# A change to a kernel

A Trainium2 kernel in raw Bass. Each change is traced through the code before it is run; then its result is given, and at the end why.

## The inputs

From the reference program:

~~~python
D_MODEL = 1024
BATCH = 1
SEQ = 1024
DEPTH = 1
DEC_BATCH = 8
DEC_SEQ = 8
PAST_LEN = 4096
PAGE_SIZE = 128
N_META = 16
MLA_HEADS = 8
MLA_Q_RANK = 256
MLA_KV_RANK = 128
MLA_NOPE = 64
MLA_ROPE = 32
MLA_V = 64
MLA_WIDTH = MLA_HEADS * MLA_V
MLA_SCALE = (MLA_NOPE + MLA_ROPE) ** -0.5
ROPE_THETA = 10000.0
Q_BLOCK = 128
HG_HEADS = 4
HG_DK = 128
HG_DV = 128
HG_WIDTH = HG_HEADS * HG_DV
HG_CHUNK = 64
N_EXPERTS = 64
TOP_K = 8
D_EXPERT = 256
D_SHARED = 256
ROUTED_SCALE = 2.5
MOE_BLOCK = 128
NORM_EPS = 1e-6
ALPHA = (2.0 * DEPTH) ** 0.25
BETA = (8.0 * DEPTH) ** -0.25
IN_SPLITS = (MLA_Q_RANK, MLA_KV_RANK, MLA_ROPE, HG_HEADS * HG_DK, HG_HEADS * HG_DK,
             HG_WIDTH, HG_WIDTH, D_MODEL, D_MODEL)
D_IN = MLA_Q_RANK + MLA_KV_RANK + MLA_ROPE + 2 * HG_HEADS * HG_DK + 2 * HG_WIDTH + 2 * D_MODEL
kernel_name = 'hybrid_mla_hgrn2_moe_step'
~~~

The reference program's inputs, by name, type and shape:

~~~text
x_prompt: float32 [1, 1024, 1024]
x_sample: float32 [8, 8, 1024]
cache_mla_ckv: float32 [1, 320, 128, 128]
cache_mla_krope: float32 [1, 320, 128, 32]
state_hgrn: float32 [1, 8, 4, 128, 128]
page_table: int32 [8, 32]
meta_tokens: float32 [16, 1024]
hg_lb_logits: float32 [2, 512]
w_in: float32 [1, 1024, 4512]
q_norm: float32 [1, 256]
kv_norm: float32 [1, 128]
w_uq: float32 [1, 256, 768]
w_uk: float32 [1, 128, 8, 64]
w_uv: float32 [1, 128, 8, 64]
hg_norm: float32 [1, 128]
w_br_mla: float32 [1, 512, 1024]
w_br_hg: float32 [1, 512, 1024]
w_out: float32 [1, 1024, 1024]
ln1_g: float32 [1, 1024]
ln1_b: float32 [1, 1024]
router_w: float32 [1, 1024, 64]
router_bias: float32 [1, 64]
w_exp_gate: float32 [1, 64, 1024, 256]
w_exp_up: float32 [1, 64, 1024, 256]
w_exp_down: float32 [1, 64, 256, 1024]
w_sh_gate: float32 [1, 1024, 256]
w_sh_up: float32 [1, 1024, 256]
w_sh_down: float32 [1, 256, 1024]
ln2_g: float32 [1, 1024]
ln2_b: float32 [1, 1024]
~~~

## The kernel

This version passes the check below. Parts that the changes do not touch are left out, as marked.

~~~python
import concourse.bass as bass
from concourse import mybir
from contextlib import ExitStack
import numpy as np
F32 = mybir.dt.float32
F32R = mybir.dt.float32r
BF16 = mybir.dt.bfloat16
I32 = mybir.dt.int32
ALU = mybir.AluOpType
ACT = mybir.ActivationFunctionType
AX = mybir.AxisListType
DM, SEQ, N_META, SAMPLES, NEW, PAST, PAGE = 1024, 1024, 16, 8, 8, 4096, 128
HEADS, NOPE, ROPE, VDIM, QRANK, CKV = 8, 64, 32, 64, 256, 128
HGH, HGD = 4, 128
EXPERTS, TOPK, DEXP = 64, 8, 256
# ... lines 16 to 19 left out
NEG = -1e30
TP = N_META + SEQ
TS = SAMPLES * NEW
T = TP + TS
NT = -(-T // 128)
LAST = T - 128 * (NT - 1)
# ... lines 26 to 28 left out
KD = DM // 128
C_Q, C_KV, C_KR = 0, QRANK, QRANK + CKV
C_HQ = C_KR + ROPE
C_HF = C_HQ + HGH * HGD
# ... lines 33 to 37 left out
CAP = 160
MAIN, REST = 128, CAP - 128
LAYERS = -(-(T - CAP) // REST)
SLOTS = EXPERTS * (CAP + REST * (LAYERS + 1))
MINIS = 256
# ... lines 43 to 46 left out
        self.tensor, self.words, self.at = tensor, words, 0
    def take(self, *shape):
        n = int(np.prod(shape))
        v = self.tensor[:, self.at:self.at + n]
        self.at += n
        assert self.at <= self.words, (self.at, self.words)
        if len(shape) == 2:
            v = v.rearrange("p (a b) -> p a b", a=shape[0])
        if len(shape) == 3:
            v = v.rearrange("p (a b c) -> p a b c", a=shape[0], b=shape[1])
        if len(shape) == 4:
            v = v.rearrange("p (a b c d) -> p a b c d", a=shape[0], b=shape[1], c=shape[2])
        return v
class Steps:
    def __init__(self, eng, sem):
        self.eng, self.sem, self.n = eng, sem, 0
# ... lines 63 to 68 left out
    def link(self, ins):
        self.did(ins)
        self.settle()
def stage_latents(nc, S, I, O):
    arena, split, PS = S.arena, S.split, S.psum
# ... lines 74 to 93 left out
    sem = S.sem
# ... lines 95 to 118 left out
    def cols(n):
# ... lines 120 to 150 left out
        for dst, src in ((cosT, I["c_cos"]), (sinT, I["c_sin"]),
                         (gq, I["q_norm"][0].rearrange("(j p) -> p j", p=128)),
                         (gkv, I["kv_norm"].rearrange("a p -> p a")),
                         (S.wuk, I["w_uk"][0].rearrange("c h n -> c (h n)")),
                         (S.wuv, I["w_uv"][0].rearrange("c h v -> c (h v)")),
                         (wq.rearrange("p j n -> p (j n)"), I["w_uq"])):
# ... lines 157 to 159 left out
    def _(pe):
# ... lines 161 to 173 left out
        for t, (kind, n, a) in enumerate(order):
# ... lines 175 to 198 left out
            elif kind == "rows":
                pe.wait_ge(c_ready, 9)
                pe.wait_ge(kr_ready, NCH)
                dst, w, first, m, p = row_banks[a]
                src = S.ckvT if w == CKV else S.krT[0:ROPE]
# ... lines 204 to 214 left out
    def _(act):
# ... lines 216 to 228 left out
        for t, (kind, n, a) in enumerate(order):
# ... lines 230 to 250 left out
            elif kind == "qn":
                act.mul(S.qh[0:NOPE, 2 * a, cols(n)], out[0:NOPE], SCALE)
                act.mul(S.qh[0:NOPE, 2 * a + 1, cols(n)], out[NOPE:2 * NOPE], SCALE).then_inc(act_free, 1)
            elif kind == "lat":
                act.copy(S.qlat[:, 4 * a:4 * a + 4].rearrange("p h t -> p (h t)"), out[:, 0:4 * LAST]).then_inc(act_free, 1)
            elif kind == "rows":
                dst, w, first, m, p = row_banks[a]
                act.copy(dst[0:p, first:first + m], bank(t)[0:p, 0:w * m].rearrange("p (i c) -> p i c", c=w)).then_inc(act_free, 1)
    @block.vector
    def _(dve):
        own = Steps(dve, dve_own)
# ... lines 262 to 275 left out
        for t, (kind, n, a) in enumerate(order):
# ... lines 277 to 280 left out
            if kind == "kr":
# ... lines 282 to 285 left out
                dve.tensor_tensor(rb[0:ROPE], out[ROPE:2 * ROPE], sinT[ROPE:2 * ROPE, cols(n)], ALU.mult).then_inc(dve_free, 1)
# ... lines 287 to 289 left out
                dve.sem_inc(kr_ready, 1)
            elif kind == "nq":
                dve.tensor_scalar(rstd[:, 0], out, 1.0 / QRANK, EPS, ALU.mult, ALU.add).then_inc(dve_free, 1)
            elif kind == "nkv":
                dve.tensor_scalar(rstd[:, 1], out, 1.0 / CKV, EPS, ALU.mult, ALU.add).then_inc(dve_free, 1)
                dve.wait_ge(rooted, n + 1)
                own.link(dve.reciprocal(rstd, rstd))
                for d, g, r in ((cqT[:, 0], gq[:, 0:1], 0), (cqT[:, 1], gq[:, 1:2], 0), (S.ckvT, gkv[:, 0:1], 1)):
                    dve.scalar_tensor_tensor(d[:, cols(n)], d[:, cols(n)], g, rstd[:, r], ALU.mult, ALU.mult).then_inc(c_ready, 1)
                dve.wait_ge(c_ready, 3 * n + 3)
            elif kind == "rope":
                dve.scalar_tensor_tensor(ra, out, SCALE, cosT[:, cols(n)], ALU.mult, ALU.mult).then_inc(dve_free, 1)
            elif kind == "ropes":
                dve.scalar_tensor_tensor(rb, out, SCALE, sinT[:, cols(n)], ALU.mult, ALU.mult).then_inc(dve_free, 1)
                await_free(dve, t)
                for j in range(4):
                    r = slice(ROPE * j, ROPE * (j + 1))
                    own.did(dve.tensor_tensor(S.qh[NOPE:NOPE + ROPE, 4 * a + j, cols(n)], ra[r], rb[r], ALU.add))
                own.settle()
    S.close(block)
def stage_prompt_attention(nc, S, I, O):
    arena, PS, sem = S.arena, S.psum, S.sem
    mark = arena.at
    QT = NT - 1
    kh = arena.take(HEADS, 128 * QT)
    vr = arena.take(QT, HEADS * VDIM)
# ... lines 316 to 328 stand in the diff
    for w, (p, i, e) in enumerate(UNITS):
        n = 1 if i < 4 else 2
        at.append(turn % 4)
        waits_for.append(max((x for x in last_in[turn % 4:turn % 4 + n] if x is not None), default=None))
# ... lines 333 to 344 left out
    for step in range(2, U + 4):
# ... lines 346 to 355 left out
    def await_copy(eng, name):
        done = sum(1 for other, n in number.items() if n <= number[name] and engine_of[other] == engine_of[name])
        eng.wait_ge(copied_act if engine_of[name] == "A" else copied_dve, done)
    def await_bank(eng, name):
        if number[name] >= 3:
            await_copy(eng, next(other for other, n in number.items() if n == number[name] - 3))
    def span(w):
        return 128 * (UNITS[w][1] + 1)
    def scores_of(w):
        return PS[:, at[w]:at[w] + len(parts(w))].rearrange("p b c -> p (b c)")[:, 0:span(w)]
    block = S.block()
    @block.sync
    def _(sp):
        sp.dma_start(causal, I["c_causal"]).then_inc(setup, 16)
# ... lines 370 to 372 left out
        for dst, dsts, src in ((O[2], O[5], S.ckv_rows), (O[3], O[6], S.kr_rows)):
            sp.dma_start(v(dst)[0:full].rearrange("(i p) c -> p i c", p=128), src[:, 0:NT - 1]).then_inc(kv_out, 16)
            sp.dma_start(v(dst)[full:TP], src[0:TAIL, NT - 1]).then_inc(kv_out, 16)
            sp.dma_start(w(dsts), src[TAIL:LAST, NT - 1]).then_inc(kv_out, 16)
# ... lines 377 to 383 left out
        own = Steps(pool, picked)
# ... lines 385 to 403 left out
    def _(pe):
# ... lines 405 to 413 left out
        def scores(w):
            p, i, e = UNITS[w]
            h = 2 * p + e
            if w % 16 == 0:
                await_copy(pe, ("k", p, 0))
# ... lines 419 to 436 stand in the diff
            for c in parts(w):
                name = ("p", w, c)
                await_bank(pe, name)
                for j in range(4 * c, min(4 * c + 4, UNITS[w][1] + 1)):
                    ins = pe.transpose(PS[:, bank(name), 128 * (j % 4):128 * (j % 4 + 1)], probs[:, w % 4, 128 * j:128 * (j + 1)], S.ident)
                ins.then_inc(staged, 1)
        def values(m):
            p, i, _ = UNITS[2 * m]
# ... lines 445 to 460 left out
        for step in range(U + 4):
# ... lines 462 to 474 left out
    def take_keys(eng, copy, p, c):
        name = ("k", p, c)
        eng.wait_ge(staged, number[name] + 1)
        copy(kh[0:NOPE, 2 * p, 512 * c:512 * (c + 1)], PS[0:NOPE, bank(name)])
        copy(kh[0:NOPE, 2 * p + 1, 512 * c:512 * (c + 1)], PS[NOPE:2 * NOPE, bank(name)]).then_inc(copied_act if c == 0 else copied_dve, 1)
    def take_values(eng, copy, i, done):
        name = ("v", i)
        eng.wait_ge(staged, number[name] + 1)
        copy(vr[:, i], PS[:, bank(name)]).then_inc(done, 1)
    def take_probs(eng, copy, w, c, done):
        name = ("p", w, c)
        eng.wait_ge(staged, number[name] + 1)
# ... lines 487 to 489 left out
    def _(act):
# ... lines 491 to 493 left out
        for step in range(U + 4):
            if step < U:
                act.wait_ge(max_ready, step + 1)
                act.activation(probs[:, step % 4, 0:span(step)], scores_of(step), ACT.Exp, bias=nmax[:, step:step + 1],
                               accum_out=sums[:, step:step + 1]).then_inc(exp_done, 1)
# ... lines 499 to 509 left out
    def _(dve):
# ... lines 511 to 514 left out
            dve.tensor_scalar(probs[:, w % 4, 0:span(w)], probs[:, w % 4, 0:span(w)], sums[:, w:w + 1], None, ALU.mult).then_inc(normed, 1)
        def take_out(m):
            p, i, _ = UNITS[2 * m]
            dve.wait_ge(o_full, m + 1)
            dve.tensor_copy(S.mlaT[:, p, 128 * i:128 * (i + 1)], PS[:, 6, 0:128]).then_inc(o_copied, 1)
# ... lines 520 to 529 stand in the diff
                    take_values(dve, dve.tensor_copy, i, copied_dve)
            if 1 <= step < U + 1:
                invert(step - 1)
            if 2 <= step < U + 2:
                w = step - 2
# ... lines 535 to 539 left out
            if step >= 5 and step % 2:
                take_out((step - 5) // 2)
    S.close(block)
    arena.at = mark
def stage_sample_attention(nc, S, I, O):
    arena, PS, sem = S.arena, S.psum, S.sem
# ... lines 546 to 549 left out
    REST = LAST
# ... lines 551 to 566 left out
    index_ready, consts, pages_in, bf_ready, qr_ready = (sem("s_" + n) for n in ("index", "consts", "pages", "bf", "qr"))
    past_in = [[sem(f"s_past{a}{e}") for e in range(2)] for a in range(2)]
    tail_full, rest_full, tail_maxed, rest_maxed, tail_exp, rest_exp = (sem("s_" + n) for n in ("tlf", "rsf", "tlm", "rsm", "tle", "rse"))
# ... lines 570 to 596 left out
    def await_copy(eng, name):
        done = sum(1 for other, n in number.items() if n <= number[name] and engine_of[other] == engine_of[name])
        eng.wait_ge(copied_act if engine_of[name] == "A" else copied_dve, done)
    def await_bank(eng, name):
        if number[name] >= 3:
            await_copy(eng, next(other for other, n in number.items() if n == number[name] - 3))
    def take_unit(eng, copy, name, dst, src):
        eng.wait_ge(turned, number[name] + 1)
        copy(dst, src).then_inc(copied_act if engine_of[name] == "A" else copied_dve, 1)
# ... lines 606 to 623 left out
        S.inputs_in = [S.keep(f"h_r{q}") for q in range(3)]
        for q, src in enumerate((I["w_rows"][:, 0:KD * 128], I["x_tiles"][0], I["w_rows"][:, KD * 128:2 * KD * 128])):
# ... lines 626 to 822 left out
        own = Steps(dve, own_s)
# ... lines 824 to 896 left out
    arena.at = mark
def stage_recurrence_inputs(nc, S, I, O):
    arena, split, PS, sem = S.arena, S.split, S.psum, S.sem
# ... lines 900 to 927 left out
    def _(sp):
        for q, (kind, p) in enumerate(pieces):
# ... lines 930 to 935 left out
            if kind == "x":
                src = I["x_tiles"][p]
            elif p < 8:
                src = I["w_rows"][:, KD * 128 * p:KD * 128 * (p + 1)]
            else:
                src = I["w_cols"][p - 5]
            sp.dma_start(raw[:, q % RING], src).then_inc(raw_in[q % RING], 16)
    @block.tensor
    def _(pe):
        for g in range(2):
            for i in range(NT):
                u = NT * g + i
                if u >= 4:
                    first = u - 4
# ... lines 950 to 963 left out
        for g in range(GROUPS):
# ... lines 965 to 969 left out
            cols = w[:, g % 4].rearrange("p s (k n) -> p s k n", k=KD)
# ... lines 971 to 1024 left out
        own = Steps(dve, own_s)
# ... lines 1026 to 1060 left out
def stage_recurrence(nc, S, I, O):
    arena, PS, sem = S.arena, S.psum, S.sem
# ... lines 1063 to 1095 left out
    S.state_out, S.merge_in = state_out, [S.keep(f"m_r{j}") for j in range(3)]
# ... lines 1097 to 1141 left out
    def _(pe):
# ... lines 1143 to 1187 left out
        def outputs(c):
# ... lines 1189 to 1196 left out
            for h in range(HGH):
                cols = slice(128 * h, 128 * (h + 1))
# ... lines 1199 to 1202 left out
            for h in range(HGH):
                cols = slice(128 * h, 128 * (h + 1))
# ... lines 1205 to 1248 left out
        for h in range(HGH):
            cols = slice(128 * h, 128 * (h + 1))
# ... lines 1251 to 1254 left out
        for b in range(NB):
# ... lines 1256 to 1258 left out
            for h in range(HGH):
                cols = slice(128 * h, 128 * (h + 1))
# ... lines 1261 to 1264 left out
    def _(act):
        def bring(c, n=128):
            p, b = c // 2, c % 2
            cols = slice(128 * c, 128 * c + n)
# ... lines 1269 to 1345 left out
        own = Steps(dve, partial)
# ... lines 1347 to 1465 left out
    arena.at = mark
def stage_merge(nc, S, I, O):
    arena, split, PS, sem = S.arena, S.split, S.psum, S.sem
    HI, LO = 0, 1
    BR, RING, WR = 4, 3, 3
    J = 2 * KD
    GATE, WORDS = KD * 128, (KD + BR) * 128
# ... lines 1473 to 1481 left out
    S.wout_in = sem("m_wout")
# ... lines 1483 to 1510 left out
    def _(sp):
        for q, piece in enumerate(pieces):
# ... lines 1513 to 1517 left out
            if kind == "x":
                n, ks = halves(a)
                src = I["x_cols"][n][:, ks]
            else:
                j, cut = a % J, span(kind)
                src = I["w_merge"][j // 2][:, WORDS * (j % 2) + cut.start:WORDS * (j % 2) + cut.stop]
# ... lines 1524 to 1660 left out
def stage_route(nc, S, I, O):
    arena, PS, sem = S.arena, S.psum, S.sem
# ... lines 1663 to 1679 left out
    before, before_b = arena.take(128), arena.take(64).bitcast(BF16)
    ones_b = arena.take(64).bitcast(BF16)
    over = arena.take(2, EXPERTS)
    ob, row0, cols = arena.take(EXPERTS), arena.take(2, EXPERTS), arena.take(2, 8)
    mini_cols = arena.take(4)
    evens, pair_row = arena.take(MINIS // 2), arena.take(MINIS // 2)
    w_in, c_in, bf_ready = sem("o_w"), sem("o_c"), sem("o_bf")
# ... lines 1687 to 1700 left out
    xg_zero, quartered, X = sem("d_xz"), sem("d_qt"), S.X
    y_out = X.stored
# ... lines 1703 to 1741 left out
    def _(pool):
# ... lines 1743 to 1757 left out
        for n in range(2):
# ... lines 1759 to 1761 left out
            for hf, (dst, src, last_row) in enumerate(((X.xg, S.x1_dram, T - 1), (X.xg_rest, X.x1_quarters, 4 * T - 1))):
                pool.indirect_dma_start(out=dst[:, n], out_offset=None, in_=src,
                                        in_offset=bass.IndirectOffsetOnAxis(ap=X.gi[:, n, 2 * hf:2 * hf + 1].bitcast(I32), axis=0),
                                        bounds_check=last_row, oob_is_err=False).then_inc(X.xg_in[n], 16)
# ... lines 1766 to 1907 left out
    def _(dve):
        own = Steps(dve, own_s)
# ... lines 1910 to 1920 left out
        def norm(i):
# ... lines 1922 to 1925 left out
            dve.scalar_tensor_tensor(y, x[0:r, s], ALPHA, PS[0:r, 2 * s:2 * s + 2].rearrange("p b c -> p (b c)"),
                                     ALU.mult, ALU.add).then_inc(sum_ready, 1)
# ... lines 1928 to 1931 left out
            dve.tensor_scalar(mv[0:r, s, 1:2], mv[0:r, s, 1:2], EPS, None, ALU.add).then_inc(var_ready, 1)
# ... lines 1933 to 1936 left out
            dve.tensor_tensor(y, y, gb[0:r, 1], ALU.add).then_inc(x1_ready, 1)
# ... lines 1938 to 1993 left out
        for z in range(2):
            m = pid[:, z:z + 1]
            own.did(dve.scalar_tensor_tensor(row0[:, 0], ob, m, one, ALU.is_le, ALU.mult, accum_out=cols[:, z, 0:1]))
            own.link(dve.scalar_tensor_tensor(row0[:, 1], ob, m, n_over, ALU.is_le, ALU.mult, accum_out=cols[:, z, 1:2]))
            own.did(dve.tensor_scalar(mini_cols[:, z:z + 1], cols[:, z, 0:1], float(EXPERTS - 1), None, ALU.min))
            own.did(dve.tensor_scalar(cols[:, z, 2:3], cols[:, z, 0:1], EXPERTS - 0.5, 1000.0, ALU.is_gt, ALU.mult))
            own.link(dve.tensor_tensor(cols[:, z, 3:4], m, cols[:, z, 1:2], ALU.subtract))
            own.link(dve.tensor_tensor(cols[:, z, 3:4], cols[:, z, 3:4], cols[:, z, 2:3], ALU.add))
            ins = dve.tensor_scalar(mini_cols[:, 2 + z:3 + z], cols[:, z, 3:4], float(LAYERS), None, ALU.min)
            if z == 0:
                own.link(ins)
# ... lines 2005 to 2011 stand in the diff
        own.link(dve.tensor_copy(X.blocks_i[0:1].rearrange("p a m -> p (a m)"), PS[0:1, 7, 0:2 * MINIS]))
        shared_hidden(1)
        def quarters():
            dve.wait_ge(X.ent_in, 16 * 5)
            for q in range(4):
                v = X.ent_rest[REST * q:REST * (q + 1), :, 0].bitcast(I32)
                dve.tensor_scalar(v, v, 4.0, float(q), ALU.mult, ALU.add).then_inc(quartered, 1)
        for i in range(NT):
# ... lines 2020 to 2023 left out
            if i >= 3:
                dve.wait_ge(y_out[i % 3], 16 * (i // 3))
            dve.scalar_tensor_tensor(y[0:r, i % 3], S.x1[i][0:r], ALPHA, PS[0:r, 2 * (i % 4):2 * (i % 4) + 2].rearrange("p b c -> p (b c)"),
                                     ALU.mult, ALU.add).then_inc(y_ready, 1)
    S.close(block)
    arena.at = mark
class ExpertBuffers:
    def __init__(self, S, mla, hq, mix):
# ... lines 2032 to 2034 left out
        entries = 2 * EXPERTS
# ... lines 2036 to 2039 left out
        at = T2 + 4 * DM
        self.ent_main = mix[:, at:at + entries].rearrange("p (n w) -> p n w", w=2)
        self.picks = Arena(mix[:, at + entries:FREE], FREE - at - entries)
        self.y = mix[:, FREE:FREE + 2 * DM].rearrange("p (s n) -> p s n", s=2)
        self.y_rest = mix[:, FREE + 2 * DM:FREE + 2 * DM + DM // 2].rearrange("p (s n) -> p s n", s=2)
        at = FREE + 5 * DM
        d0 = mix[:, at:at + 2 * DM]
        self.ent_rest = mix[:, at + 2 * DM:at + 2 * DM + entries].rearrange("p (n w) -> p n w", w=2)
        self.x_rest = self.small.take(2, 4, REST)
        self.raw = [[g0, u0, d0], [g1, u1, d1]]
# ... lines 2050 to 2056 stand in the diff
        self.ent_in, self.gi_ready = S.keep("e_en"), S.keep("e_gi")
        self.x1_quarters = S.x1_dram.rearrange("t (q c) -> (t q) c", q=4)
        self.y_quarters = S.y_dram.rearrange("t (q c) -> (t q) c", q=4)
        self.stored = [S.keep(f"d_yo{j}") for j in range(3)]
def stage_experts(nc, S, I, O):
    split, PS, sem, X = S.split, S.psum, S.sem, S.X
    raw, xg, xg_rest, y, y_rest, x_rest, ent_main, ent_rest, gi, wi, si = X.raw, X.xg, X.xg_rest, X.y, X.y_rest, X.x_rest, X.ent_main, X.ent_rest, X.gi, X.wi, X.si
    sg, h = X.small.take(DEXP), X.small.take(DEXP)
    sg_rest, up_rest, h_rest = (X.small.take(128) for _ in range(3))
    hT_rest = X.small.take(2, REST)
# ... lines 2067 to 2072 left out
    y_out, y_free = ([sem(f"e_{n}{s}") for s in range(2)] for n in ("yo", "yf"))
    si_ready, passed = sem("e_si"), sem("e_ps")
    rounded, parted = ([sem(f"e_{n}{j}") for j in range(3)] for n in ("hi", "lo"))
    xr_full, xr_rounded, xr_parted = sem("e_xrf"), sem("e_xrh"), [sem("e_xrl0"), sem("e_xrl1")]
    main_full, rest_full, sig_ready, gated, h_made = (sem("e_" + n) for n in ("gm", "gr", "sg", "gg", "hm"))
    hT_full, hr_rounded, hr_parted = sem("e_ht"), sem("e_hrh"), sem("e_hrl")
    part_full, part_copied = sem("e_pf"), sem("e_pc")
    xrest_full, xrest_copied = sem("e_xef"), sem("e_xec")
    XBANK, MBANK, RBANK, DBANK, EBANK, HBANK = (0, 1), 2, 3, (4, 5), 6, 7
    HI, LO = 0, 1
# ... lines 2083 to 2094 stand in the diff
        return wdr if j == DOWN else wr[:, s, j]
    def half(v, r):
        return v[:, 4 * r:4 * r + 4]
    def turned(r):
        return PS[:, XBANK[r]].rearrange("p (k t) -> p k t", k=4)
    def turned_rest():
        return PS[:, EBANK, 256:512]
# ... lines 2102 to 2105 left out
    def _(sp):
        def weights(s, j, e):
            name = ("w_exp_gate", "w_exp_up", "w_exp_down")[j]
            src = I[name][bass.ds(e, 1)].rearrange("a p n -> p (a n)")
            sp.dma_start(raw[s][j], src).then_inc(raw_in[j][s], 16)
        for j in (GATE, UP):
            sp.wait_ge(parted[j], 1)
        with sp.Fori(0, LASTP) as it:
            for s in range(2):
                n = 2 * it + s
                sp.wait_ge(rest_full, n + 1)
                weights(s, GATE, n + 2)
# ... lines 2118 to 2136 stand in the diff
                sp.wait_ge(mini_copied, m + 1)
                weights(s, DOWN, e)
    @block.gpsimd
    def _(pool):
        def pick(dst, s, at, sem, count):
            pool.tensor_copy(dst[:, s, 0:2].bitcast(I32), ent_main[:, bass.ds(at, 1)].rearrange("p a w -> p (a w)").bitcast(I32)).then_inc(sem, 1)
            pool.tensor_copy(dst[:, s, 2:4].bitcast(I32), ent_rest[:, bass.ds(at, 1)].rearrange("p a w -> p (a w)").bitcast(I32)).then_inc(sem, 1)
            pool.wait_ge(sem, count)
            pool.sem_inc(passed, 1)
        def gather(s, turn, at):
            n = 2 * turn + s
            pick(gi, s, at, gi_ready, 2 * n + 2)
            for hf, (dst, src, last_row) in enumerate(((xg, S.x1_dram, T - 1), (xg_rest, X.x1_quarters, 4 * T - 1))):
                pool.indirect_dma_start(out=dst[:, s], out_offset=None, in_=src,
                                        in_offset=bass.IndirectOffsetOnAxis(ap=gi[:, s, 2 * hf:2 * hf + 1].bitcast(I32), axis=0),
                                        bounds_check=last_row, oob_is_err=False).then_inc(xg_in[s], 16)
# ... lines 2153 to 2158 stand in the diff
                pool.wait_ge(y_out[1 - s], 32 * (turn + s))
            pool.sem_inc(y_free[1 - s], 1)
            pick(si, s, at, si_ready, 2 * n + 2)
            pool.wait_ge(part_copied, 3 * n + 6)
            pool.sem_inc(passed, 1)
            for hf, (dst, src, last_row) in enumerate(((S.y_dram, y, T - 1), (X.y_quarters, y_rest, 4 * T - 1))):
                pool.indirect_dma_start(out=dst, in_=src[:, s], in_offset=None, compute_op=ALU.add,
                                        out_offset=bass.IndirectOffsetOnAxis(ap=si[:, s, 2 * hf:2 * hf + 1].bitcast(I32), axis=0),
                                        bounds_check=last_row, oob_is_err=False).then_inc(y_out[s], 16)
        def body(it, gathers, ends, first=False):
            for s in range(2):
                n = 2 * it + s
                if not ends:
                    pool.wait_ge(h_made, 2 * n + 2)
                    pool.sem_inc(passed, 1)
                    factors(*ahead(s, it, 2), n + 2)
                if s < gathers:
                    pool.wait_ge(xr_full, 2 * (n + 2))
                    pool.sem_inc(passed, 1)
                    gather(*ahead(s, it, 3), n + 3)
                scatter(s, it, n, first)
        for j in range(3):
            pool.wait_ge(X.stored[j], 16 * 3)
        pool.sem_inc(y_free[0], 1)
        pool.wait_ge(xr_full, 2)
        gather(0, 1, 2)
        body(0, 2, False, first=True)
# ... lines 2186 to 2211 stand in the diff
            n = 2 * turn_ + s
            if r == 0:
                pe.wait_ge(xg_in[s], 32 * (turn_ + 1))
            if not first:
# ... lines 2216 to 2218 left out
            for j in range(4):
                k = 4 * r + j
                ins = pe.transpose(PS[:, XBANK[r], 128 * j:128 * (j + 1)], xg[:, s, 128 * k:128 * (k + 1)], S.ident)
            ins.then_inc(xr_full, 1)
        def turn_rest(s, turn_):
            for c in range(2):
                ins = pe.transpose(PS[:, EBANK, 256 + 128 * c:256 + 128 * (c + 1)], xg_rest[:, s, 128 * c:128 * (c + 1)], S.ident)
            ins.then_inc(xrest_full, 1)
        def rest_products(s):
# ... lines 2228 to 2233 left out
            ins.then_inc(rest_full, 1)
        def gate_up(s, turn_, first=False):
            n = 2 * turn_ + s
            pe.wait_ge(xrest_copied, n + 1)
# ... lines 2238 to 2254 left out
        def turn_h(s, turn_):
            pe.wait_ge(h_made, 2 * (2 * turn_ + s) + 2)
            for f in range(2):
                pe.transpose(PS[:, HBANK, MAIN * f:MAIN * (f + 1)], h[:, 128 * f:128 * (f + 1)], S.ident)
            pe.transpose(PS[:, HBANK, 2 * MAIN:2 * MAIN + 2 * REST], h_rest[0:2 * REST], S.ident[0:2 * REST, 0:2 * REST]).then_inc(hT_full, 1)
        def down(s, turn_, c):
            n = 2 * turn_ + s
            if c == 0:
                pe.wait_ge(parted[DOWN], n + 1)
# ... lines 2264 to 2278 left out
        def down_rest(s, turn_, following):
            n = 2 * turn_ + s
            pe.wait_ge(part_copied, 3 * n + 3)
            if following:
                pe.wait_ge(xrest_copied, n + 3)
            down_rest_products(s).then_inc(part_full, 1)
        def body(it, ends):
            for s in range(2):
                one, two = ahead(s, it, 1), ahead(s, it, 2)
                if not (ends and s):
                    gate_up(*one)
                if not ends:
                    turn(*two, 0, before=2 * it + s)
                    turn_rest(*two)
                    turn(*two, 1)
                down(s, it, 0)
                down(s, it, 1)
                down_rest(s, it, not ends)
                if not (ends and s):
                    turn_h(*one)
        def first_turns(s):
            turn(s, 0, 0, first=(s == 0))
            turn_rest(s, 0)
            turn(s, 0, 1, first=(s == 0))
        first_turns(0)
        gate_up(0, 0, first=True)
        first_turns(1)
        turn_h(0, 0)
# ... lines 2307 to 2328 stand in the diff
    def _(act):
        def round_weights(s, turn_, j):
            act.wait_ge(raw_in[j][s], 16 * (turn_ + 1))
            act.copy(parts(s, j)[:, HI], raw[s][j]).then_inc(rounded[j], 1)
# ... lines 2333 to 2335 left out
        def gate_rest():
            act.activation(sg_rest[0:2 * REST], PS[0:2 * REST, RBANK, 0:128], ACT.Sigmoid)
            act.copy(up_rest[0:2 * REST], PS[2 * REST:4 * REST, RBANK, 0:128]).then_inc(sig_ready, 1)
        def sigmoid_rest(s, turn_):
            act.wait_ge(rest_full, 2 * turn_ + s + 1)
# ... lines 2341 to 2350 left out
        def part_rest(s, turn_):
            act.wait_ge(part_full, 3 * (2 * turn_ + s) + 3)
            act.copy(y_rest[:, s], PS[:, EBANK, 0:256]).then_inc(part_copied, 1)
        def body(it, ends):
            for s in range(2):
                one, two = ahead(s, it, 1), ahead(s, it, 2)
                if not ends:
                    round_weights(*two, GATE)
                if not (ends and s):
                    sigmoid_rest(*one)
                if not ends:
                    round_weights(*two, UP)
                if not (ends and s):
                    sigmoid_main(*one)
                if not ends:
                    round_half(*two, 0)
                    round_half(*two, 1)
                act.wait_ge(y_free[s], it + 1)
                part(s, it, 0)
                part(s, it, 1)
                part_rest(s, it)
                if ends:
                    act.copy(spare[:, 4 + s:5 + s], S.ident[:, 0:1]).then_inc(mini_copied, 1)
                if not (ends and s):
                    round_weights(*one, DOWN)
                    round_h(*one)
        for j in range(3):
            act.copy(spare[:, j:j + 1], S.ident[:, 0:1]).then_inc(part_copied, 1)
# ... lines 2379 to 2390 left out
        with act.Fori(0, LASTP) as it:
            body(it, False)
        body(LASTP, True)
        pairs = mini_pairs(act)
        with act.Fori(0, pairs) as it:
            for s in range(2):
# ... lines 2397 to 2403 stand in the diff
    def _(dve):
        def part_weights(s, turn_, j):
            dve.wait_ge(rounded[j], 2 * turn_ + s + 1)
            dve.tensor_tensor(parts(s, j)[:, LO], raw[s][j], parts(s, j)[:, HI].bitcast(F32), ALU.subtract).then_inc(parted[j], 1)
# ... lines 2408 to 2410 left out
        def copy_rest(s, turn_):
            dve.wait_ge(xrest_full, 2 * turn_ + s + 1)
            dve.tensor_copy(x_rest.rearrange("p c q r -> p (c q r)"), turned_rest()).then_inc(xrest_copied, 1)
        def hidden_rest(s, turn_):
# ... lines 2415 to 2417 left out
            dve.tensor_tensor(sg_rest[0:p], sg_rest[0:p], PS[0:p, RBANK, 0:128], ALU.mult).then_inc(gated, 1)
            dve.wait_ge(gated, 2 * n + 1)
            dve.scalar_tensor_tensor(h_rest[0:p], sg_rest[0:p], wi[0:p, s, 1:2], up_rest[0:p], ALU.mult, ALU.mult).then_inc(h_made, 1)
        def hidden_main(s, turn_):
# ... lines 2422 to 2425 left out
            dve.scalar_tensor_tensor(h, sg, wi[:, s, 0:1], PS[:, MBANK, DEXP:2 * DEXP], ALU.mult, ALU.mult).then_inc(h_made, 1)
# ... lines 2427 to 2430 left out
        def body(it, ends):
            for s in range(2):
                one, two = ahead(s, it, 1), ahead(s, it, 2)
                if not ends:
                    part_weights(*two, GATE)
                if not (ends and s):
                    hidden_rest(*one)
                if not ends:
                    part_weights(*two, UP)
                if not (ends and s):
                    hidden_main(*one)
                if not ends:
                    copy_rest(*two)
                    part_half(*two, 0)
                    part_half(*two, 1)
                if not (ends and s):
                    part_weights(*one, DOWN)
                    part_h(*one)
# ... lines 2449 to 2453 left out
        part_weights(0, 0, UP)
        hidden_rest(0, 0)
        part_weights(1, 0, GATE)
        part_weights(1, 0, UP)
        part_weights(0, 0, DOWN)
        hidden_main(0, 0)
        copy_rest(1, 0)
        part_half(1, 0, 0)
        part_half(1, 0, 1)
        part_h(0, 0)
# ... lines 2464 to 2484 stand in the diff
def stage_out(nc, S, I, O):
    arena, PS, sem = S.arena, S.psum, S.sem
    mark = arena.at
    y = arena.take(NT, DM)
# ... lines 2489 to 2526 left out
    def _(pool):
        pool.wait_ge(gb_in, 32)
        for i in range(NT - 1):
            r = rows(i)
            pool.wait_ge(scaled, i + 1)
            pool.tensor_tensor(y[0:r, i], y[0:r, i], gb[0:r, 1], ALU.add).then_inc(done, 1)
    @block.vector
    def _(dve):
        own = Steps(dve, own_s)
        def moments(i):
# ... lines 2537 to 2541 left out
            dve.tensor_scalar(mv[0:r, i, 1:2], mv[0:r, i, 1:2], EPS, None, ALU.add).then_inc(var_ready, 1)
# ... lines 2543 to 2563 left out
    arena.at = mark
# ... lines 2565 to 2568 left out
        self.psum = ctx.enter_context(nc.psum_tensor("banks", [128, 8, 512], F32))
# ... lines 2570 to 2572 left out
    def sem(self, name):
        self.sems.append(self.nc.alloc_semaphore(name))
        return self.sems[-1]
# ... lines 2576 to 2581 left out
        arena = Arena(part.enter_context(self.nc.sbuf_tensor(name, [128, words], kind)), words)
# ... lines 2583 to 2603 left out
def build(nc, I, O):
    with ExitStack() as ctx:
        S = State(nc, ctx)
        S.ident = S.base.take(128)
        S.ident_b = S.base.take(64).bitcast(BF16)
        S.pairs_i = S.base.take(2).bitcast(I32)
        mla = S.space("mla", 4 * T).tensor
        S.mlaT = mla[:, :].rearrange("p (a t) -> p a t", a=4)
        S.early = mla[:, :]
        S.raw = S.space("raw", RAW).tensor[:, :]
        a = S.space("keys", HEADS * VDIM + 2 * T + NT * CKV + 10 * 128)
        S.wuv = a.take(HEADS * VDIM)
        S.ckvT, S.krT = a.take(T), a.take(T)
        S.ckv_rows = a.take(NT, CKV)
        S.qs_c, S.qs_r = a.take(4, 128), a.take(4, 128)
        S.qt_c, S.qt_r = a.take(128), a.take(128)
        a = S.space("queries", HEADS * (T + LAST + NOPE) + NT * ROPE)
        S.qh = a.take(HEADS, T)
        S.qlat = a.take(HEADS, LAST)
        S.wuk = a.take(HEADS * NOPE)
        S.kr_rows = a.take(NT, ROPE)
        S.split = S.space("latents_split", 4 * KD * CH + 6 * KD * 128 + 4 * KD * ROPE, F32R)
        S.arena = S.space("latents_rest")
        stage_latents(nc, S, I, O)
        S.shut(4)
        S.arena = S.space("prompt")
        stage_prompt_attention(nc, S, I, O)
        S.shut(3)
        S.arena = S.space("sample")
# ... lines 2633 to 2636 left out
        S.hq = hq[:, :].rearrange("p (h t) -> p h t", h=HGH)
        hg = S.space("hg", HGH * T + NT * 1024 + 512)
        S.hf = hg.take(HGH, T)
        S.hrows = hg.take(NT, 1024)
        S.gain_b = hg.take(512)
        S.split = S.space("inputs_split", 2 * KD * T + 8 * KD * 128, F32R)
        S.arena = S.space("inputs_rest")
        stage_recurrence_inputs(nc, S, I, O)
        S.shut(4)
        S.arena = S.space("recurrence")
        stage_recurrence(nc, S, I, O)
        S.shut(3)
        S.table = nc.dram_tensor("slot_table", [SLOTS, 2], I32).ap()
        S.x1_dram = nc.dram_tensor("x1_rows", [T, DM], F32).ap()
        S.y_dram = nc.dram_tensor("y_rows", [T, DM], F32).ap()
        mix = S.space("mix", KD * T + KD * DM)
        S.merged = mix.take(KD, T)
        S.wout = mix.take(KD, DM)
        S.split = S.space("merge_split", 2 * KD * CH + 16 * CH + 6 * (KD + 4) * 128, F32R)
        S.arena = S.space("merge_rest")
        stage_merge(nc, S, I, O)
        S.shut(4)
        S.split = S.space("mix_split", MIX_SPLIT * (2 * DM + 4 * 128), F32R)
        a = S.arena = S.space("route")
        S.xT = a.take(KD, T)
        x1 = a.take(NT - 3, DM)
        S.x1 = [S.raw[:, DM * i:DM * (i + 1)] if i < 3 else x1[:, i - 3] for i in range(NT)]
        S.x_pair, S.gain_bias = (mla[:, 2 * DM * j:2 * DM * (j + 1)].rearrange("p (a n) -> p a n", a=2) for j in range(2))
        S.w_shared = hq[:, 0:2 * KD * DEXP].rearrange("p (j k n) -> p j k n", j=2, k=KD)
        S.X = ExpertBuffers(S, mla, hq, mix.tensor)
# ... lines 2667 to 2669 left out
        S.split = S.space("split", SPLIT, F32R)
        stage_experts(nc, S, I, O)
        S.shut(0)
        S.arena = S.space("out")
        stage_out(nc, S, I, O)
def constants():
# ... lines 2676 to 2681 left out
    causal = np.where(k[None, :] <= k[:, None], 0.0, NEG).astype(np.float32)
# ... lines 2683 to 2695 left out
    table = np.zeros((SLOTS, 2), np.int32)
# ... lines 2697 to 2710 left out
def kernel(**inputs):
# ... lines 2712 to 2714 left out
    arrays, I = {}, {}
# ... lines 2716 to 2732 left out
    first = [C_Q, C_Q + 128, C_KV] + [c + 128 * h for h in range(HGH) for c in (C_HQ, C_HF)]
# ... lines 2734 to 2752 left out
        I[name] = nc.dram_tensor(f"in_{name}", a.shape, mybir.dt.from_np(a.dtype), kind="ExternalInput").ap()
# ... lines 2754 to 2757 left out
~~~

## The check

Each version is built for the chip and then run in the instruction-level simulator with its race detector on. The run must end, and the outputs must be finite and agree with the reference within bounds. A version can fail by a data race, a semaphore race, a deadlock, NaN or inf, wrong values, a read of memory that it has not written, or a refusal by the build. The simulator fills memory that was never written with NaN and refuses most reads of bytes that still belong to an earlier tile.

## Change 1, to the kernel above

~~~diff
--- before.py
+++ after.py
@@ -316,13 +316,13 @@
     probs = arena.take(4, 128 * QT)
     pT = arena.take(4, 128 * QT)
     causal = arena.take(128)
-    causal_b = arena.take(64).bitcast(BF16)
     UNITS = [(p, i, e) for p in range(HEADS // 2) for i in (7, 0, 6, 1, 5, 2, 4, 3) for e in range(2)]
     U = len(UNITS)
     sums, nmax = arena.take(U), arena.take(U)
     setup, bf_ready, kr_ready, kv_out = sem("a_setup"), sem("a_bf"), sem("a_kr"), sem("a_out")
     s_full, max_ready, exp_done, rinv_ready, normed = sem("a_s"), sem("a_max"), sem("a_e"), sem("a_ri"), sem("a_nm")
     staged, copied_act, copied_dve = sem("a_st"), sem("a_cpa"), sem("a_cpd")
+    masked = sem("a_mk")
     o_full, o_copied, picked = sem("a_of"), sem("a_oc"), sem("a_pick")
     K = NOPE + ROPE
     at, last_in, waits_for, turn = [], [None] * 4, [], 0
@@ -419,18 +419,12 @@
                 await_copy(pe, ("k", p, 1))
             if w % 16 < 2:
                 pe.wait_ge(kr_ready, h + 1)
-            if w == 0:
-                pe.wait_ge(bf_ready, 2)
             if waits_for[w] is not None:
                 pe.wait_ge(exp_done, waits_for[w] + 1)
             for c in parts(w):
                 n = min(512, span(w) - 512 * c)
-                diag = i // 4 == c
                 ins = pe.matmul(PS[:, at[w] + c, 0:n], S.qh[0:K, h, 128 * i:128 * (i + 1)], kh[0:K, h, 512 * c:512 * c + n],
-                                start=True, stop=not diag)
-                if diag:
-                    d = 128 * (i % 4)
-                    ins = pe.matmul(PS[:, at[w] + c, d:d + 128], S.ident_b, causal_b, start=False, stop=True)
+                                start=True, stop=True)
             ins.then_inc(s_full, 1)
         def turn_probs(w):
             pe.wait_ge(normed, w + 1)
@@ -520,10 +514,12 @@
         dve.tensor_copy(S.ident_b, S.ident).then_inc(bf_ready, 1)
         take_keys(dve, dve.tensor_copy, 0, 1)
         dve.wait_ge(setup, 16)
-        dve.tensor_copy(causal_b, causal).then_inc(bf_ready, 1)
         for step in range(U + 4):
             if step < U:
                 dve.wait_ge(s_full, step + 1)
+                d = 128 * UNITS[step][1]
+                dve.tensor_tensor(scores_of(step)[:, d:d + 128], scores_of(step)[:, d:d + 128], causal, ALU.add).then_inc(masked, 1)
+                dve.wait_ge(masked, step + 1)
                 dve.tensor_reduce(nmax[:, step:step + 1], scores_of(step), AX.X, ALU.max, negate=True).then_inc(max_ready, 1)
             if step == 1:
                 for i in range(0, QT, 2):
@@ -2005,7 +2001,7 @@
         ins.then_inc(cols_ready, 1)
         own.link(dve.scalar_tensor_tensor(pair_row[0:1], evens[0:1], ob[0:1, EXPERTS - 1:EXPERTS], ones[0:1], ALU.is_lt, ALU.mult,
                                           accum_out=cols[0:1, 0, 7:8]))
-        own.link(dve.tensor_scalar(cols[0:1, 0, 7:8], cols[0:1, 0, 7:8], 1.0, None, ALU.max))
+        own.link(dve.tensor_scalar(cols[0:1, 0, 7:8], cols[0:1, 0, 7:8], 2.0, None, ALU.max))
         own.did(dve.tensor_copy(S.pairs_i[0:1, 0:1], cols[0:1, 0, 7:8]))
         shared_gate(1)
         dve.wait_ge(tab_full, 1)
@@ -2050,7 +2046,7 @@
         self.xg = hq[:, 0:2 * DM].rearrange("p (s n) -> p s n", s=2)
         self.xg_rest = hq[:, 2 * DM:2 * DM + DM // 2].rearrange("p (s n) -> p s n", s=2)
         self.gi, self.wi, self.si = self.picks.take(2, 4), self.picks.take(2, 2), self.picks.take(2, 4)
-        self.ent_mini = self.picks.take(2, 2)
+        self.ent_mini, self.mini = self.picks.take(2, 2), self.picks.take(2, 2)
         self.blocks_i = self.picks.take(2, MINIS).bitcast(I32)
         self.raw_in = [[S.keep(f"e_{n}{s}") for s in range(2)] for n in ("wg", "wu", "wd")]
         self.xg_in, self.wi_ready = ([S.keep(f"e_{n}{s}") for s in range(2)] for n in ("xg", "wi"))
@@ -2083,12 +2079,13 @@
     GATE, UP, DOWN = 0, 1, 2
     PRODUCTS = ((HI, HI), (HI, LO), (LO, HI))
     LASTP = EXPERTS // 2 - 1
-    ent_mini = X.ent_mini
+    ent_mini, picked = X.ent_mini, X.mini
     mini_in, mini_x = [sem("e_mi0"), sem("e_mi1")], [sem("e_mx0"), sem("e_mx1")]
     mini_out = [sem("e_mo0"), sem("e_mo1")]
-    mini_index, mini_full, mini_copied, mini_free = (sem("e_m" + n) for n in ("q", "f", "c", "r"))
+    mini_index, mini_full, mini_copied = (sem("e_m" + n) for n in ("q", "f", "c"))
+    mini_free = [sem("e_mr0"), sem("e_mr1")]
     def mini_pairs(eng):
-        return eng.value_load(S.pairs_i[0:1, 0:1], min_val=1, max_val=MINIS // 2)
+        return eng.value_load(S.pairs_i[0:1, 0:1], min_val=2, max_val=MINIS // 2)
     def ahead(s, it, j):
         return (s + j) % 2, it + (s + j) // 2
     def parts(s, j):
@@ -2118,19 +2115,35 @@
                 weights(s, UP, n + 2)
                 sp.wait_ge(part_copied, 3 * n + 3)
                 weights(1 - s, DOWN, n + 1)
+        overflow = S.table.rearrange("(r e) w -> r e w", e=EXPERTS)[CAP:].rearrange("(j r) e w -> j e r w", r=REST)
+        def expert(m):
+            return sp.value_load(X.blocks_i[0:1, 0, bass.ds(m, 1)], min_val=0, max_val=EXPERTS - 1)
+        def entries(s, m, e):
+            j = sp.value_load(X.blocks_i[0:1, 1, bass.ds(m, 1)], min_val=0, max_val=LAYERS)
+            for q in range(4):
+                src = overflow[bass.ds(j, 1), bass.ds(e, 1)].rearrange("j e r w -> (j e r) w")
+                sp.dma_start(ent_mini[REST * q:REST * (q + 1), s].bitcast(I32), src).then_inc(mini_in[s], 16)
+        first = [expert(0), expert(1)]
+        for s in range(2):
+            entries(s, s, first[s])
+        sp.wait_ge(rest_full, EXPERTS - 1)
+        weights(0, GATE, first[0])
+        weights(0, UP, first[0])
         sp.wait_ge(part_copied, 6 * LASTP + 3)
         weights(1, DOWN, EXPERTS - 1)
-        overflow = S.table.rearrange("(r e) w -> r e w", e=EXPERTS)[CAP:].rearrange("(j r) e w -> j e r w", r=REST)
+        sp.wait_ge(rest_full, EXPERTS)
+        weights(1, GATE, first[1])
+        weights(1, UP, first[1])
+        for s in range(2):
+            sp.wait_ge(mini_copied, s + 1)
+            weights(s, DOWN, first[s])
         pairs = mini_pairs(sp)
-        with sp.Fori(0, pairs) as it:
+        with sp.Fori(1, pairs) as it:
             for s in range(2):
                 m = 2 * it + s
-                e = sp.value_load(X.blocks_i[0:1, 0, bass.ds(m, 1)], min_val=0, max_val=EXPERTS - 1)
-                j = sp.value_load(X.blocks_i[0:1, 1, bass.ds(m, 1)], min_val=0, max_val=LAYERS)
-                sp.wait_ge(mini_free, m + 1)
-                for q in range(4):
-                    src = overflow[bass.ds(j, 1), bass.ds(e, 1)].rearrange("j e r w -> (j e r) w")
-                    sp.dma_start(ent_mini[REST * q:REST * (q + 1), s].bitcast(I32), src).then_inc(mini_in[s], 16)
+                e = expert(m)
+                sp.wait_ge(mini_index, 5 * m + 5)
+                entries(s, m, e)
                 sp.wait_ge(rest_full, EXPERTS - 1 + m)
                 weights(s, GATE, e)
                 weights(s, UP, e)
@@ -2153,6 +2166,20 @@
         def factors(s, turn, at):
             pool.tensor_copy(wi[:, s, 0:1], ent_main[:, bass.ds(at, 1), 1:2].rearrange("p a w -> p (a w)")).then_inc(wi_ready[s], 1)
             pool.tensor_copy(wi[0:2 * REST, s, 1:2], ent_rest[0:2 * REST, bass.ds(at, 1), 1:2].rearrange("p a w -> p (a w)")).then_inc(wi_ready[s], 1)
+        def mini_gather(s, it):
+            m = 2 * it + s
+            pool.wait_ge(mini_index, 5 * m + 15)
+            pool.wait_ge(xrest_full, EXPERTS - 1 + m)
+            pool.sem_inc(passed, 1)
+            pool.indirect_dma_start(out=xg_rest[:, s], out_offset=None, in_=X.x1_quarters,
+                                    in_offset=bass.IndirectOffsetOnAxis(ap=picked[:, s, 0:1].bitcast(I32), axis=0),
+                                    bounds_check=4 * T - 1, oob_is_err=False).then_inc(mini_x[s], 16)
+        def mini_scatter(s, it):
+            pool.wait_ge(mini_copied, 2 * it + s + 3)
+            pool.sem_inc(passed, 1)
+            pool.indirect_dma_start(out=X.y_quarters, in_=y_rest[:, s], in_offset=None, compute_op=ALU.add,
+                                    out_offset=bass.IndirectOffsetOnAxis(ap=picked[:, s, 0:1].bitcast(I32), axis=0),
+                                    bounds_check=4 * T - 1, oob_is_err=False).then_inc(mini_out[s], 16)
         def scatter(s, turn, at, first=False):
             n = 2 * turn + s
             if s or not first:
@@ -2186,26 +2213,26 @@
         with pool.Fori(1, LASTP - 1) as it:
             body(it, 2, False)
         body(LASTP - 1, 1, False)
-        body(LASTP, 0, True)
+        for s in range(2):
+            pool.sem_inc(mini_free[s], 1)
+        scatter(0, LASTP, EXPERTS - 2)
+        for s in range(2):
+            mini_gather(s, 0)
+        scatter(1, LASTP, EXPERTS - 1)
+        pool.wait_ge(y_out[1], 32 * (LASTP + 1))
+        mini_scatter(0, 0)
+        pool.wait_ge(mini_out[0], 16)
+        mini_scatter(1, 0)
         pairs = mini_pairs(pool)
-        pool.wait_ge(y_out[1], 32 * (LASTP + 1))
-        pool.sem_inc(mini_free, 2)
-        with pool.Fori(0, pairs) as it:
+        with pool.Fori(1, pairs) as it:
             for s in range(2):
-                pool.wait_ge(mini_index, 4 * (2 * it + s) + 4)
-                pool.wait_ge(xrest_full, EXPERTS - 1 + 2 * it + s)
-                pool.sem_inc(passed, 1)
-                pool.indirect_dma_start(out=xg_rest[:, s], out_offset=None, in_=X.x1_quarters,
-                                        in_offset=bass.IndirectOffsetOnAxis(ap=ent_mini[:, s, 0:1].bitcast(I32), axis=0),
-                                        bounds_check=4 * T - 1, oob_is_err=False).then_inc(mini_x[s], 16)
-            for s in range(2):
-                pool.wait_ge(mini_copied, 2 * it + s + 3)
-                pool.sem_inc(passed, 1)
-                pool.indirect_dma_start(out=X.y_quarters, in_=y_rest[:, s], in_offset=None, compute_op=ALU.add,
-                                        out_offset=bass.IndirectOffsetOnAxis(ap=ent_mini[:, s, 0:1].bitcast(I32), axis=0),
-                                        bounds_check=4 * T - 1, oob_is_err=False).then_inc(mini_out[s], 16)
-                pool.wait_ge(mini_out[s], 16 * (it + 1))
-                pool.sem_inc(mini_free, 1)
+                pool.wait_ge(mini_out[s], 16 * it)
+                pool.sem_inc(mini_free[s], 1)
+                mini_gather(s, it)
+            mini_scatter(0, it)
+            pool.wait_ge(mini_out[0], 16 * (it + 1))
+            mini_scatter(1, it)
+        pool.wait_ge(mini_out[1], 16 * pairs)
     @block.tensor
     def _(pe):
         def turn(s, turn_, r, first=False, before=None):
@@ -2307,22 +2334,28 @@
         with pe.Fori(0, LASTP) as it:
             body(it, False)
         body(LASTP, True)
+        def mini_turn(s, it):
+            pe.wait_ge(mini_x[s], 16 * (it + 1))
+            for c in range(2):
+                ins = pe.transpose(PS[:, XBANK[0], 128 * c:128 * (c + 1)], xg_rest[:, s, 128 * c:128 * (c + 1)], S.ident)
+            ins.then_inc(xrest_full, 1)
         def mini(s, it):
             m = 2 * it + s
-            pe.wait_ge(mini_x[s], 16 * (it + 1))
-            pe.wait_ge(mini_copied, m + 2)
-            turn_rest(s, None)
             pe.wait_ge(xrest_copied, EXPERTS + 1 + m)
             for j in (GATE, UP):
                 pe.wait_ge(raw_in[j][s], 16 * (EXPERTS // 2 + it + 1))
             rest_products(s)
+            if s == 0:
+                mini_turn(1, it)
             pe.wait_ge(h_made, 2 * EXPERTS + 1 + m)
             pe.transpose(PS[:, HBANK, 2 * MAIN:3 * MAIN], h_rest, S.ident).then_inc(hT_full, 1)
+            pe.wait_ge(mini_copied, m + 2)
             pe.wait_ge(hr_parted, EXPERTS + 1 + m)
             pe.wait_ge(raw_in[DOWN][s], 16 * (EXPERTS // 2 + it + 1))
             down_rest_products(s).then_inc(mini_full, 1)
         pairs = mini_pairs(pe)
         with pe.Fori(0, pairs) as it:
+            mini_turn(0, it)
             for s in range(2):
                 mini(s, it)
     @block.scalar
@@ -2397,7 +2430,8 @@
                 m = 2 * it + s
                 act.wait_ge(rest_full, EXPERTS + 1 + m)
                 gate_rest()
-                act.wait_ge(mini_free, m + 1)
+                act.wait_ge(y_out[s], 32 * (LASTP + 1))
+                act.wait_ge(mini_free[s], it + 1)
                 act.wait_ge(mini_full, m + 1)
                 act.copy(y_rest[:, s], PS[:, EBANK, 0:256]).then_inc(mini_copied, 1)
     @block.vector
@@ -2464,21 +2498,31 @@
         with dve.Fori(0, LASTP) as it:
             body(it, False)
         body(LASTP, True)
+        def mini_entries(s, it):
+            dve.wait_ge(mini_in[s], 64 * (it + 1))
+            dve.wait_ge(mini_free[s], it + 1)
+            for q in range(4):
+                r = slice(REST * q, REST * (q + 1))
+                dve.tensor_scalar(picked[r, s, 0:1].bitcast(I32), ent_mini[r, s, 0:1].bitcast(I32), 4.0, float(q), ALU.mult, ALU.add).then_inc(mini_index, 1)
+            dve.tensor_copy(picked[:, s, 1:2], ent_mini[:, s, 1:2]).then_inc(mini_index, 1)
+        def mini_x_rest(m):
+            dve.wait_ge(xrest_full, EXPERTS + 1 + m)
+            dve.tensor_copy(x_rest.rearrange("p c q r -> p (c q r)"), PS[:, XBANK[0], 0:256]).then_inc(xrest_copied, 1)
+        dve.sem_inc(mini_index, 10)
         pairs = mini_pairs(dve)
         with dve.Fori(0, pairs) as it:
-            for s in range(2):
-                dve.wait_ge(mini_in[s], 64 * (it + 1))
-                for q in range(4):
-                    v = ent_mini[REST * q:REST * (q + 1), s, 0:1].bitcast(I32)
-                    dve.tensor_scalar(v, v, 4.0, float(q), ALU.mult, ALU.add).then_inc(mini_index, 1)
+            mini_entries(0, it)
+            mini_x_rest(2 * it)
+            mini_entries(1, it)
             for s in range(2):
                 m, p = 2 * it + s, 2 * REST
-                dve.wait_ge(xrest_full, EXPERTS + 1 + m)
-                dve.tensor_copy(x_rest.rearrange("p c q r -> p (c q r)"), turned_rest()).then_inc(xrest_copied, 1)
+                if s == 0:
+                    mini_x_rest(m + 1)
                 dve.wait_ge(sig_ready, 2 * EXPERTS + 1 + m)
                 dve.tensor_tensor(sg_rest[0:p], sg_rest[0:p], PS[0:p, RBANK, 0:128], ALU.mult).then_inc(gated, 1)
+                dve.wait_ge(mini_index, 5 * m + 15)
                 dve.wait_ge(gated, 2 * EXPERTS + 1 + m)
-                dve.scalar_tensor_tensor(h_rest[0:p], sg_rest[0:p], ent_mini[0:p, s, 1:2], up_rest[0:p], ALU.mult, ALU.mult).then_inc(h_made, 1)
+                dve.scalar_tensor_tensor(h_rest[0:p], sg_rest[0:p], picked[0:p, s, 1:2], up_rest[0:p], ALU.mult, ALU.mult).then_inc(h_made, 1)
                 dve.wait_ge(hT_full, EXPERTS + 1 + m)
                 dve.tensor_copy(hT_rest.rearrange("p f t -> p (f t)"), PS[:, HBANK, 2 * MAIN:2 * MAIN + 2 * REST]).then_inc(hr_parted, 1)
     S.close(block)
~~~

### Trace

1. Hunks in order.
   - Prompt attention drops `causal_b` and adds semaphore `masked`.
   - `scores` loses the bf16 mask matmul and the `bf_ready` wait.
   - DVE adds `causal` in place in PSUM, then reduces.
   - Route: the pair floor goes from 1.0 to 2.0.
   - `ExpertBuffers` gains `self.mini`, `[2, 2]`, four words.
   - Experts: `picked`, and `mini_free` becomes two semaphores.
   - SP preloads minis 0 and 1, then runs `Fori(1, pairs)`.
   - Pool gets `mini_gather`/`mini_scatter` and a peeled first pair.
   - PE gets `mini_turn` into `XBANK[0]`; the `mini_copied` wait moves.
   - ACT waits on `y_out[s]` and `mini_free[s]`.
   - DVE gets `mini_entries`, `mini_x_rest` and `sem_inc(mini_index, 10)`.

2. Mask position. `d = 128 * UNITS[step][1]`, and `span` is 128(i+1). For i=7, columns 896:1024 of the flattened two banks; for i=0, columns 0:128. The old second matmul hit part i//4 at 128(i%4), the same place. `causal` has the query as row and the key as column, and identity-transposed times it gave the same matrix.

3. Mask operands. One tensor input in PSUM, one in SBUF, fp32 output to PSUM: the Trainium skill's PSUM page allows one PSUM tensor input and 4-byte writes on VectorE. `causal` arrives by `setup`, and DVE retains `dve.wait_ge(setup, 16)`. The reduce follows `dve.wait_ge(masked, step + 1)`, so the same-engine read-after-write is held.

4. Can PE or ACT touch the bank during the add? `s_full` comes from the unit's last matmul. ACT waits `max_ready`, set by the reduce after the mask. PE reuses a bank only after `exp_done` of its last occupant. Both are closed. Every remaining matmul in `scores` uses `start=True`, so no accumulation there depends on written bits.

5. The removed wait `pe.wait_ge(bf_ready, 2)`. `bf_ready` now reaches 1 only, from the `ident_b` copy. The printed PE lines have no other wait on it, and lines 405 to 413 are left out. The only printed consumer of `ident_b` in the stage was the removed matmul.

6. Pair floor. `pairs` is at least 2, matching `min_val=2`, so `Fori(1, pairs)` has at least one trip. Unused minis get the expert clamped to 63 and the layer clamped to `LAYERS`; `SLOTS` has `LAYERS + 1` layers, so the read is inside the table. The blocks are computed for all 256 minis.

7. `mini_index` counts. The start is 10, and each `mini_entries` adds 5, so mini m ends at 5m+15. Pool and DVE wait for exactly that. SP reuses `ent_mini[s]` for m after 5m+5, the end of m-2: m=2 waits 15, m=3 waits 20. The 10 is issued on DVE before its other increments.

8. `picked` reuse. `mini_entries(s, it)` waits `mini_free[s]` ≥ it+1. Pool gives 1 initially; at trip it it increments after `mini_out[s]` ≥ 16·it, which is the completed scatter of it-1. The gather read finished before that, through `mini_x`, PE, ACT and `mini_copied`. DVE's own read of the factor is finished because `hT_full` needs `h_made`. The first reads have writers: four index ops of 32 rows and one full copy.

9. First entries. SP loads `ent_mini` for both slots right after its expert loop, before any of the waits that follow the loop. These are new bytes within `picks`, used only by minis; `blocks_i` and the table come from the earlier stage. `mini_in[s]` gets 4×16=64, and DVE waits 64.

10. Weights. `weights(0, GATE, first[0])` waits `rest_full` 63, which is expert 62 finished with slot 0; slot 1 waits 64. DOWN slot 0 waits `mini_copied` 1, ACT's mark after `part_rest(0, LASTP)`; slot 1 waits 2. In the loop m=2 waits `rest_full` 65 and `mini_copied` 3, both mini 0 done. `raw_in` gets its 33rd load, as PE waits 16·(32+it+1).

11. Does the peeled Pool order hang? `scatter(0, 31)` first raises `y_free[1]` to 32, so ACT can do `part(1, 31, ...)`. `mini_gather(0, 0)` waits 15: DVE finishes its last body, which needs expert 63's hidden values and no Pool work after `scatter(0, 31)`. PE finishes expert 63's down, then `mini_turn(0, 0)` takes `mini_x[0]`=16 and raises `xrest_full` to 65. DVE's `mini_x_rest(0)` passes, and `mini_entries(1, 0)` reaches 20. `mini_gather(1, 0)` passes, then `scatter(1, 31)`. No cycle.

12. Trip it=1. PE's `mini_turn(1, 1)` sits before the wait on `h_made` of mini 2 and needs `mini_x[1]`=32, which needs `mini_index` 30, which needs SP's entries for m=3. SP reaches them after `mini_copied` 3 and `mini_index` 20, both from pair 0. Pool needs `mini_out[1]` ≥ 16 and then increments. DVE's `mini_entries(1, 1)` follows `mini_x_rest(2)`, which needs only `mini_turn(0, 1)`. The last trip has the same form, and Pool ends on `mini_out[1]` ≥ 16·pairs.

13. `XBANK[0]` and `x_rest`. Could `mini_turn` collide with a DVE read of bank 0? `mini_turn(1, it)` follows the wait `xrest_copied` ≥ 65+2it, and the next `mini_turn(0)` follows 66+2it. For the first, the rounding reads of expert 63's half precede its products in the omitted part of `gate_up`; the printed lines do not show those waits in full. `mini_x_rest(m + 1)` overwrites `x_rest` after a transpose issued behind `rest_products(m)`, and the skill's TensorE page says matmuls complete in program order.

14. `xg_rest` and EBANK. The gather of m waits `xrest_full` 63+m, the turn of m-2. The down products wait `mini_copied` m+2, the previous copy out of EBANK; the transposes no longer use EBANK, so moving that wait is harmless. HBANK and `hT_rest` go through `hr_parted` and in-order PE work. RBANK's next products follow `h_made`.

15. `y_rest` and accumulation. ACT's mini copy waits `y_out[s]` ≥ 1024, both slots' 32 turns of 32, plus `mini_free[s]`. The first mini scatter follows `y_out[1]` ≥ 1024, and `scatter(1, 31)` already awaited `y_out[0]`. Mini 1 waits `mini_out[0]`, and mini 2 waits `mini_out[1]` ≥ 16 before its gather. The mini accumulates stay serial, as the skill's DMA page requires for shared bytes.

16. Weighing: no fault is met. The riskiest new access is the early overwrite of `x_rest` by `mini_x_rest(m + 1)`, closed by its `xrest_full` wait behind `rest_products`. Left over are unseen waits on `bf_ready`, the four-word growth of `picks`, and the register arithmetic `16 * pairs`. The forecast is a pass.

Verdict before the run: it passes the check (chance of passing: 83 in 100).

### Result

The version passed the check. It also gave the right result on a Trainium2 chip.

## Why change 1 passed

A near version failed with a data race:

~~~text
PsumBankConflict: PSUM bank conflict (core 0): Activation READ(banks) and the earlier PE WRITE(banks) both use PSUM bank 6, partitions 0-31, and nothing orders them: the earlier instruction is PE instruction #12106 and engine Activation is only synchronized with PE instructions through #12104.
Prior Instruction I-14682 :  PE Matmult out=[dt.float32@banks_set+3456:[[4096, 128], [1, 128]]] in=[dt.float32@base_set:[[200, 128], [1, 128]], dt.float32@hq_set+2176:[[4416, 128], [1, 128]]] start_tensor_calc=True stop_tensor_calc=True is_transpose=True tile_size=(128, 128) tile_position=(0, 0)  update:S[e_xef]++1
[cut]
~~~

From that version to this one (the hunks that bear on the fault; 5 others are left out):

~~~diff
--- before.py
+++ after.py
@@ -2333,5 +2337,7 @@
         def mini_turn(s, it):
             pe.wait_ge(mini_x[s], 16 * (it + 1))
-            turn_rest(s, None)
+            for c in range(2):
+                ins = pe.transpose(PS[:, XBANK[0], 128 * c:128 * (c + 1)], xg_rest[:, s, 128 * c:128 * (c + 1)], S.ident)
+            ins.then_inc(xrest_full, 1)
         def mini(s, it):
             m = 2 * it + s
@@ -2502,5 +2508,5 @@
         def mini_x_rest(m):
             dve.wait_ge(xrest_full, EXPERTS + 1 + m)
-            dve.tensor_copy(x_rest.rearrange("p c q r -> p (c q r)"), turned_rest()).then_inc(xrest_copied, 1)
+            dve.tensor_copy(x_rest.rearrange("p c q r -> p (c q r)"), PS[:, XBANK[0], 0:256]).then_inc(xrest_copied, 1)
         dve.sem_inc(mini_index, 10)
         pairs = mini_pairs(dve)
~~~

The change moves `pe.wait_ge(mini_copied, m + 2)` from before the transposes of a mini to just before `down_rest_products(s)`. The transposes then run ahead of ACT's copy out of `PS[:, EBANK, 0:256]`. What keeps this right is the target in `mini_turn`, `PS[:, XBANK[0], ...]`, bank 0, with `mini_x_rest` reading the same place.

The near version called `turn_rest(s, None)` there, which writes `PS[:, EBANK, 256...]`. The message's output offset 3456 is 6 × 512 + 384, bank 6, the second transpose. Its input `hq_set+2176` is 2048 + 128, slot 0 of `xg_rest`, and it updates `e_xef`. ACT was synchronized only through PE #12104, and the write is #12106. The ACT read is likely `part_rest` of expert 63, just before `mini_turn(0, 0)`; the message does not name it. Different columns do not help: the skill's PSUM page makes the hazard one of bank × quadrant, as the message does.

In the starting kernel both the turn and the down products stood behind the `mini_copied` wait. Here the down products keep it. Bank 0 is guarded between minis by `pe.wait_ge(xrest_copied, EXPERTS + 1 + m)` ahead of each following `mini_turn`. The five hunks left out are not printed; the message names nothing beyond this bank 6 conflict.

The trace in hindsight. The forecast was right. Step 14 decided it: "the transposes no longer use EBANK, so moving that wait is harmless". Step 13 closed bank 0 between minis.

Step 15 is false in "mini 2 waits `mini_out[1]` ≥ 16 before its gather": mini 2 is slot 0, and its gather follows `mini_out[0]` ≥ 16. The `mini_out[1]` ≥ 16 wait comes after that gather and before `mini_scatter(0, 1)`, so the mini accumulates are still serial.

Step 9 is false where it calls the `ent_mini` slots "new bytes": `ent_mini` was already taken from `picks` in the starting kernel, and only `self.mini` (`picked`) is new. The conclusion does not depend on it.

Step 16 ranked the `x_rest` overwrite above the bank choice, though the near run broke on the bank. Step 5 and the bank 0 handover from expert 63 in step 13 rested on left-out lines; the simulator pass reports no fault in either.

To carry over. When a PE wait is moved past transposes so that they run early, check the PSUM bank they write against every other engine's read that the wait used to hold back, by bank and quadrant and not by column.
